# Modulated transformer block: sigmoid-based attention, gated convolution branch and gated MLP

A Trainium2 kernel in Tile, and a series of changes to it. Each change is traced through the code, then its result is given.

The kernel forms modulation columns from `ca`, normalises `x` and keeps the result as high and low F32R parts `hh` and `hl`, which fill the four `big` slots. Outside attention, a float32 product of such high and low parts is built from three F32R matmuls (high by high, high by low, low by high) that accumulate in one PSUM bank. Queries, keys, values and gates go to DRAM tiles; the gates and the MLP use seven-product block schemes on half-size operands. Attention then runs per head and row block, while the generator `fillers()` issues the convolution branch between its steps. Tile pools with a fixed number of slots per tag, together with the framework's tracking of reads and writes, order the engines.

## The inputs

The reference program's inputs, by name, type and shape:

~~~text
x: float32 [1, 1024, 1024]
c: float32 [1, 1024]
ada_w: float32 [1, 1024, 6144]
ada_b: float32 [1, 6144]
ln1_g: float32 [1, 1024]
w_in: float32 [1, 1024, 8192]
q_norm_g: float32 [1, 64]
k_norm_g: float32 [1, 64]
conv_w: float32 [1, 3, 1024]
w_branch_a: float32 [1, 1024, 1024]
w_branch_b: float32 [1, 1024, 1024]
w_out: float32 [1, 1024, 1024]
ln2_g: float32 [1, 1024]
w_ffn_gate: float32 [1, 1024, 2816]
w_ffn_up: float32 [1, 1024, 2816]
w_ffn_down: float32 [1, 2816, 1024]
~~~

## The kernel

This version passes the check below. Parts that the changes do not touch are left out, as marked.

~~~python
from contextlib import ExitStack
import numpy as np
import concourse.bass as bass
import concourse.tile as tile
from concourse import mybir
from concourse.masks import make_identity
F32 = mybir.dt.float32
F32R = mybir.dt.float32r
AF = mybir.ActivationFunctionType
ALU = mybir.AluOpType
AX = mybir.AxisListType
PSUM = bass.MemoryType.PSUM
DRAM = bass.MemoryType.DRAM
P = 128
T = 1024
D = 1024
KT = D // P
H = 16
DH = 64
HID = 2816
NWARM = 8
SECS = (2, 4, 3, 5)
NH = HID // P
EPS = 1e-6
def block_kernel(tc, x, x_t, cols, ada_1, ada_2, ada_row, w_qkv, w_cg, w_a, w_b, w_o, w_g, w_u, w_d, out):
    nc = tc.nc
    st = ExitStack()
    const = st.enter_context(tc.tile_pool(name="const", bufs=1, reuse_waits="tile"))
    bigp = st.enter_context(tc.tile_pool(name="bigp", bufs=1, reuse_waits="tile"))
    drp = st.enter_context(tc.tile_pool(name="drp", bufs=1, space=DRAM))
    uid = [0]
    def nm(s):
        uid[0] += 1
        return f"{s}_{uid[0]}"
    def big():
        return bigp.tile([P, KT, 512], F32R, tag="big", bufs=4, name=nm("big"))
    wps = [None, 0, 0]
    def open_w(name, nraw, n):
        es = ExitStack()
        wps[:] = [es.enter_context(tc.tile_pool(name=name, bufs=1, reuse_waits="tile")), nraw, n]
        return es
    def load_w(src):
        wp, nraw, bufs = wps
        raw = wp.tile([P, 1024], F32, tag="raw", bufs=nraw, name=nm("raw"))
        nc.sync.dma_start(raw, src)
        hi = wp.tile([P, 1024], F32R, tag="whi", bufs=bufs, name=nm("whi"))
        lo = wp.tile([P, 1024], F32R, tag="wlo", bufs=bufs, name=nm("wlo"))
        nc.scalar.activation(hi, raw, AF.Copy)
        nc.vector.tensor_tensor(out=lo, in0=raw, in1=hi.bitcast(F32), op=ALU.subtract)
        return hi, lo
    d_q = [drp.tile([KT, P, T], F32, name=f"d_q{e}") for e in range(2)]
    d_k = [drp.tile([KT, P, T], F32, name=f"d_k{e}") for e in range(2)]
    d_v = drp.tile([H, P, KT, P], F32, name="d_v")
    d_yb = [[drp.tile([P, KT, 512], F32, name=f"d_yb{e}{n}") for n in range(2)] for e in range(2)]
    d_ya = [[drp.tile([P, KT, 512], F32, name=f"d_ya{e}{n}") for n in range(2)] for e in range(2)]
    d_sga = drp.tile([KT, P, T], F32, name="d_sga")
    d_sgb = drp.tile([KT, P, T], F32, name="d_sgb")
    d_mb = drp.tile([KT, P, T], F32, name="d_mb")
    d_g = [drp.tile([P, D], F32, name=f"d_g{e}") for e in range(2)]
    d_x1 = drp.tile([KT, P, D], F32, name="d_x1")
    d_t = {q: drp.tile([P, 2, 4, 512], F32, name=f"d_t{q}") for q in (5, 4, 6, 3)}
    dm = const.tile([P, D], F32, name="dm")
# ... lines 63 to 65 left out
    ones = const.tile([P, P], F32, name="ones")
    nc.vector.memset(ones, 1.0)
    nhalf = const.tile([P, 8], F32, name="nhalf")
    nc.vector.memset(nhalf, -0.5)
    cst = const.tile([P, 82], F32, name="cst")
# ... lines 71 to 76 left out
    mod = const.tile([P, 4, 8], F32, name="mod")
    rqs = ExitStack()
    rqp = rqs.enter_context(tc.tile_pool(name="rqp", bufs=1, side="right", reuse_waits="tile"))
    rq = rqp.tile([P, 2, 8, H], F32, name="rq")
    def rstd_of(ss, scale, pool, w, r=None, eng=nc.gpsimd):
        m = pool.tile([P, 8], F32, tag="rs_m", bufs=3, name=nm("rs_m"))
        if r is None:
            r = pool.tile([P, 8], F32, tag="rs_r", bufs=3, name=nm("rs_r"))[:, :w]
        eng.tensor_scalar(out=m[:, :w], in0=ss, scalar1=scale, scalar2=EPS, op0=ALU.mult, op1=ALU.add)
        nc.gpsimd.tensor_tensor(out=r, in0=m[:, :w], in1=nhalf[:, :w], op=ALU.pow)
        return r
    def half_prod(ps, w, fh, fl):
        wh = w[0].rearrange("p (k m) -> p k m", k=4)
        wl = w[1].rearrange("p (k m) -> p k m", k=4)
        for k in range(4):
            nc.tensor.matmul(ps, wh[:, k, :], fh[:, k, :], start=(k == 0), stop=False)
            nc.tensor.matmul(ps, wh[:, k, :], fl[:, k, :], start=False, stop=False)
            nc.tensor.matmul(ps, wl[:, k, :], fh[:, k, :], start=False, stop=(k == 3))
    def tt(eng, out, a, b, op):
        eng.tensor_tensor(out=out, in0=a, in1=b, op=op)
    psA = ExitStack()
    pps = psA.enter_context(tc.tile_pool(name="psA", bufs=1, space=PSUM, reuse_waits="tile"))
    def ps_pj():
        return pps.tile([P, 512], F32, tag="pj", bufs=5, name=nm("pj"))
    def ps_tr():
        return pps.tile([P, 512], F32, tag="tr", bufs=2, name=nm("tr"))
    def ps_md():
        return pps.tile([P, 512], F32, tag="md", bufs=1, name=nm("md"))
    sw = open_w("wpa", 3, 6)
    def in_order(i0):
        prev = {}
        for i in nc.cur_bb.bb.instructions[i0:]:
            if i.engine in prev:
                tc.add_manual_dep(i, prev[i.engine].name,
                                  mybir.DependencyInfo(mybir.DependencyClass.NoSync, mybir.DependencyReason.DATA),
                                  reason="in_order")
            prev[i.engine] = i
    i0 = len(nc.cur_bb.bb.instructions)
    s1 = ExitStack()
    sp = s1.enter_context(tc.tile_pool(name="start", bufs=1, reuse_waits="tile"))
    csig = const.tile([P, 8], F32, name="csig")
    nc.scalar.activation(csig, ct, AF.Sigmoid)
    ca = const.tile([P, 8], F32, name="ca")
    nc.vector.tensor_tensor(out=ca, in0=ct, in1=csig, op=ALU.mult)
    xt = sp.tile([P, KT, T], F32, name="xt")
    sqb = bigp.tile([P, 4, T], F32, tag="big", bufs=4, name=nm("sqb"))
    adb = bigp.tile([P, 2, KT, 256], F32, tag="big", bufs=4, name=nm("adb"))
# ... lines 124 to 128 left out
    def load_ada(e):
        ad = adb[:, e] if e < 2 else sp.tile([P, KT, 256], F32, tag="ada", bufs=3, name=nm("ada"))
        nc.sync.dma_start(ad, ada_1[e])
        ads.append(ad)
    def load_wq(qt):
        wp, nraw, bufs = wps
        raw = wp.tile([P, 1024], F32, tag="raw", bufs=nraw, name=nm("raw"))
        nc.sync.dma_start(raw, w_qkv[0, qt])
        hi = wp.tile([P, 1024], F32R, tag="whi", bufs=bufs, name=nm("whi"))
        lo = wp.tile([P, 1024], F32R, tag="wlo", bufs=bufs, name=nm("wlo"))
        wraw.append(raw)
        wq.append((hi, lo))
    wraw = []
    def split_wq(k):
        cs = slice(k % 2 * 512, k % 2 * 512 + 512)
        hi, lo = wq[k // 2]
        nc.scalar.activation(hi[:, cs], wraw[k // 2][:, cs], AF.Copy)
        nc.gpsimd.tensor_tensor(out=lo[:, cs], in0=wraw[k // 2][:, cs], in1=hi[:, cs].bitcast(F32), op=ALU.subtract)
# ... lines 147 to 150 left out
    a1 = const.tile([P, 8], F32, name="a1")
    def mod_sums(e):
        ad = ads[e]
        acc = sp.tile([P, 256], F32, tag="acc", bufs=2, name=nm("acc"))
        accs[e] = acc
        nc.vector.tensor_scalar(out=acc, in0=ad[:, 0, :], scalar1=ca[:, 0:1], scalar2=None, op0=ALU.mult)
        yield
        for k in range(1, KT):
            nc.vector.scalar_tensor_tensor(out=acc, in0=ad[:, k, :], scalar=ca[:, k:k + 1], in1=acc,
                                           op0=ALU.mult, op1=ALU.add)
            yield
    accs = {}
    def mod_end(e):
        acc = accs.pop(e)
        ps = ps_md()
        for j in range(2):
            nc.tensor.matmul(ps[:, j:j + 1], acc[:, j * P:(j + 1) * P], ones[:, 0:1], start=True, stop=True)
        nc.vector.tensor_tensor(out=mod[:, 0:2, e], in0=ps[:, :2], in1=acol[:, 0:2, e], op=ALU.add)
        nc.vector.scalar_tensor_tensor(out=a1[:, e:e + 1], in0=mod[:, 1, e:e + 1], scalar=1.0,
                                       in1=ln1[:, e:e + 1], op0=ALU.add, op1=ALU.mult)
# ... lines 171 to 189 left out
    def bcast(n):
        for i in range(4):
            nc.tensor.matmul(rsp[n][:, i * P:(i + 1) * P], rts[n][:, i:i + 1].broadcast_to([P, P]), ident,
                             start=True, stop=True)
    rs = sp.tile([P, T], F32, name="rs")
    hh = [big() for n in range(2)]
    hl = [big() for n in range(2)]
    def mod_cols(m, acc, k0, kn):
        ps = ps_md()
        for j in range(kn):
            nc.tensor.matmul(ps[:, j:j + 1], acc[:, j * P:(j + 1) * P], ones[:, 0:1], start=True, stop=True)
        nc.vector.tensor_tensor(out=mod[:, m, k0:k0 + kn], in0=ps[:, :kn], in1=acol[:, m, k0:k0 + kn], op=ALU.add)
    def norm_x(k, n):
        src = xt[:, k, n * 512:(n + 1) * 512]
        nc.vector.tensor_tensor(out=src, in0=src, in1=rs[:, n * 512:(n + 1) * 512] if k else rsp[n], op=ALU.mult)
    def make_h(k, n):
        src = xt[:, k, n * 512:(n + 1) * 512]
        nc.scalar.activation(src, src, AF.Identity, scale=a1[:, k:k + 1], bias=mod[:, 0, k:k + 1])
        nc.scalar.activation(hh[n][:, k, :], src, AF.Copy)
        nc.gpsimd.tensor_tensor(out=hl[n][:, k, :], in0=src, in1=hh[n][:, k, :].bitcast(F32), op=ALU.subtract)
    def mm_tok(ps, i, w, k0, k1, parts=(0, 1, 2)):
        n, t0 = i // 4, (i % 4) * P
        for k in range(k0, k1):
            wh = w[k // 2][0][:, (k % 2) * 512:(k % 2) * 512 + 512]
            wl = w[k // 2][1][:, (k % 2) * 512:(k % 2) * 512 + 512]
            sh = hh[n][:, k, t0:t0 + P]
            sl = hl[n][:, k, t0:t0 + P]
            for q, (a, b) in enumerate(((sh, wh), (sh, wl), (sl, wh))):
                if q in parts:
                    nc.tensor.matmul(ps, a, b, start=(k == 0 and q == 0), stop=(k == KT - 1 and q == 2))
    NPRE = 7
    for _ in ms0:
        pass
    def sums(k):
        ms = mod_sums(k)
        for j in range(8):
            next(ms)
            if j in (3, 5):
                norm_x(k, j // 4)
            yield
# ... lines 230 to 242 left out
    NPRE = 7
    pss = [ps_pj() for i in range(5)] + [ps_tr() for i in range(2)]
    def real(k, i0, i1):
        for parts in ((0,), (1,), (2,)):
            for i in range(i0, i1):
                mm_tok(pss[i], i, wq, k, k + 1, parts)
# ... lines 249 to 271 left out
    ap = s2.enter_context(tc.tile_pool(name="pha", bufs=1, reuse_waits="tile"))
    s2b = ExitStack()
    mp = s2b.enter_context(tc.tile_pool(name="phm", bufs=1, side="right", reuse_waits="tile"))
    def side_work(a, b):
        while True:
            done = 0
            for g, n in ((a, 2), (b, 1)):
                for j in range(n):
                    try:
                        next(g)
                    except StopIteration:
                        done += 1
                        break
                    yield
            if done == 2:
                return
    def mods_later():
        for sec in SECS:
            acc = mp.tile([P, D], F32, tag="macc", bufs=2, name=nm("macc"))
            for k in range(8):
                ad = mp.tile([P, D], F32, tag="mada", bufs=2, name=nm("mada"))
                nc.scalar.dma_start(ad, ada_2[SECS.index(sec), k])
                if k == 0:
                    nc.vector.tensor_scalar(out=acc, in0=ad, scalar1=ca[:, k:k + 1], scalar2=None, op0=ALU.mult)
                else:
                    nc.vector.scalar_tensor_tensor(out=acc, in0=ad, scalar=ca[:, k:k + 1], in1=acc,
                                                   op0=ALU.mult, op1=ALU.add)
                yield
            yield
            yield
            if sec in (3, 4):
                mod_cols(sec - 1, acc, 0, 8)
            else:
                e = 0 if sec == 2 else 1
                gb_ = mp.tile([P, D], F32, tag="mgb", bufs=1, name=nm("mgb"))
                nc.scalar.dma_start(gb_, ada_row[e:e + 1, :].broadcast_to([P, D]))
                for n in range(2):
                    ps = ps_md()
                    nc.tensor.matmul(ps, ones, acc[:, n * 512:(n + 1) * 512], start=True, stop=True)
                    nc.vector.tensor_tensor(out=gb_[:, n * 512:(n + 1) * 512], in0=ps,
                                            in1=gb_[:, n * 512:(n + 1) * 512], op=ALU.add)
                nc.scalar.dma_start(d_g[e], gb_)
            yield
    def factors():
        for j in range(4):
            b = [[mp.tile([P, 512], F32, tag=f"tb{e}{n}", bufs=1, name=nm("tb")) for n in range(2)] for e in range(2)]
            for e in range(2):
                for n in range(2):
                    tt(nc.gpsimd, b[e][n], hh[n][:, 4 * e + j, :].bitcast(F32), hl[n][:, 4 * e + j, :].bitcast(F32), ALU.add)
                yield
            tt(nc.gpsimd, b[0][1], b[0][1], b[0][0], ALU.subtract)
            tt(nc.gpsimd, b[1][1], b[1][1], b[0][1], ALU.subtract)
            yield
            tt(nc.gpsimd, b[0][0], b[1][1], b[0][0], ALU.subtract)
            tt(nc.gpsimd, b[1][0], b[1][0], b[1][1], ALU.subtract)
            yield
            for q, t in ((5, b[1][1]), (4, b[0][1]), (6, b[0][0]), (3, b[1][0])):
                ts = mp.tile([P, 2, 512], F32R, tag="ts", bufs=2, name=nm("ts"))
                nc.scalar.activation(ts[:, 0], t, AF.Copy)
                tt(nc.vector, ts[:, 1], t, ts[:, 0].bitcast(F32), ALU.subtract)
                nc.scalar.dma_start(d_t[q][:, :, j, :], ts.bitcast(F32))
                if q in (4, 3):
                    yield
    ml = side_work(mods_later(), factors())
    def finish_qk(ps, i, ch, is_k):
        sq = ap.tile([P, 512], F32, tag="qsq", bufs=2, name=nm("qsq"))
        nc.scalar.activation(sq, ps, AF.Square)
        ss = ap.tile([P, 8], F32, tag="qss", bufs=3, name=nm("qss"))
        nc.vector.tensor_reduce(out=ss, in_=sq.rearrange("p (h d) -> p h d", d=DH), op=ALU.add, axis=AX.X)
        qn = ap.tile([P, 512], F32, tag="qn", bufs=3, name=nm("qn"))
        if is_k:
            r = rstd_of(ss, 1.0 / DH, ap, 8)
            nc.vector.tensor_tensor(out=qn.rearrange("p (h d) -> p h d", d=DH),
                                    in0=ps.rearrange("p (h d) -> p h d", d=DH),
                                    in1=r.unsqueeze(2).broadcast_to([P, 8, DH]), op=ALU.mult)
        else:
            nc.scalar.activation(qn, ps, AF.Copy)
            rstd_of(ss, 1.0 / DH, ap, 8, rq[:, 0, i, 8 * ch:8 * ch + 8])
            nc.gpsimd.tensor_scalar(out=rq[:, 1, i, 8 * ch:8 * ch + 8], in0=rq[:, 0, i, 8 * ch:8 * ch + 8],
                                    scalar1=-1.0, scalar2=None, op0=ALU.mult)
        yield
        tr = ps_tr()
        for j in range(4):
            nc.tensor.transpose(tr[:, j * P:(j + 1) * P], qn[:, j * P:(j + 1) * P], ident)
        g = kgc if is_k else qgc
        dst = d_k if is_k else d_q
        hi = ap.tile([P, 512], F32R, tag="qhi", bufs=3, name=nm("qhi"))
        lo = ap.tile([P, 512], F32R, tag="qlo", bufs=3, name=nm("qlo"))
        nc.scalar.activation(hi, tr, AF.Identity, scale=g)
        nc.vector.scalar_tensor_tensor(out=lo, in0=tr, scalar=g, in1=hi.bitcast(F32), op0=ALU.mult, op1=ALU.subtract)
        for e, t in ((0, hi), (1, lo)):
            nc.scalar.dma_start(dst[e][4 * ch:4 * ch + 4, :, i * P:(i + 1) * P].rearrange("j p t -> p j t"),
                                t.rearrange("p (j t) -> p j t", j=4).bitcast(F32))
    def finish_v(ps, i, ch):
        vs = ap.tile([P, 8, P], F32R, tag="vs", bufs=2, name=nm("vs"))
        pv = ps.rearrange("p (h d) -> p h d", d=DH)
        nc.scalar.activation(vs[:, :, :DH], pv, AF.Copy)
        nc.vector.tensor_tensor(out=vs[:, :, DH:], in0=pv, in1=vs[:, :, :DH].bitcast(F32), op=ALU.subtract)
        nc.scalar.dma_start(d_v[8 * ch:8 * ch + 8, :, i, :].rearrange("h p d -> p h d"), vs.bitcast(F32))
    GR, NG = 3, 3
    tails, nml = [], 0
    for cc in range(6):
        kind, ch = cc // 2, cc % 2
        w = wq if cc == 0 else [load_w(w_qkv[cc, j]) for j in range(4)]
        for i in ((5, 6, 0, 1, 2, 3, 4, 7) if cc == 0 else range(8)):
            if cc == 0 and i < NPRE:
                ps = pss[i]
                mm_tok(ps, i, w, 7, 8)
            else:
                ps = ps_pj()
                mm_tok(ps, i, w, 0, 8)
            while len(tails) >= 2:
                next(tails.pop(0), None)
            if kind < 2:
                tails.append(finish_qk(ps, i, ch, kind == 1))
                next(tails[-1])
            else:
                finish_v(ps, i, ch)
            if cc > 0:
                while nml < 70 / 36 * ((cc - 1) * 8 + i + 1):
                    nml += 1
                    next(ml, None)
            if (cc, i) == (5, 4):
                for _ in ml:
                    pass
                s2b.close()
                gws = ExitStack()
                gw = gws.enter_context(tc.tile_pool(name="wpg", bufs=1, side="right", reuse_waits="tile"))
# ... lines 400 to 405 left out
    pps = psG.enter_context(tc.tile_pool(name="psG", bufs=1, space=PSUM, reuse_waits="tile"))
    sg_ = ExitStack()
    gp = sg_.enter_context(tc.tile_pool(name="phg1", bufs=1, reuse_waits="tile"))
    def g_bank():
        return pps.tile([P, 512], F32, tag="e", bufs=8, name=nm("e"))
    def g_raw(src):
        raw = gw.tile([P, 1024], F32, tag="raw", bufs=GR, name=nm("raw"))
        nc.sync.dma_start(raw, src)
        return raw
    def g_split(src):
        hi = gw.tile([P, 512], F32R, tag="whi", bufs=8, name=nm("whi"))
        lo = gw.tile([P, 512], F32R, tag="wlo", bufs=8, name=nm("wlo"))
        nc.scalar.activation(hi, src, AF.Copy)
        tt(nc.vector, lo, src, hi.bitcast(F32), ALU.subtract)
        return hi, lo
    ft = {q: gp.tile([P, 2, 4, 512], F32R, name=f"ft{q}") for q in (5, 4, 6, 3)}
    fac = {0: (hh[0][:, 0:4], hl[0][:, 0:4]), 1: (hh[0][:, 4:8], hl[0][:, 4:8]), 2: (hh[1][:, 4:8], hl[1][:, 4:8])}
    for q, t in ft.items():
        fac[q] = (t[:, 0], t[:, 1])
    def g_prod(w, q):
        ps = g_bank()
        half_prod(ps, w, *fac[q])
        return ps
    gates = [(sec, dst, j) for sec, dst in ((4, d_sgb), (3, d_sga)) for j in range(4)]
    pre = {}
    def first_two(g):
        sec, _, j = gates[g]
        raw = g_raw(w_cg[sec, j])
        return g_prod(g_split(raw[:, :512]), 0), g_prod(g_split(raw[:, 512:]), 1), raw
    for g in range(NG):
        pre[g] = first_two(g)[:2]
    for q, t in ft.items():
        nc.sync.dma_start(t.bitcast(F32), d_t[q])
    for g, (sec, dst, j) in enumerate(gates):
        p1, p2, raw = (*pre[g], g_raw(w_cg[sec, j])) if g in pre else first_two(g)
        raw2 = g_raw(w_cg[sec, j + 4])
        a11, a12, a21, a22 = raw[:, :512], raw[:, 512:], raw2[:, :512], raw2[:, 512:]
        s1, s2_, s3, s4 = (gp.tile([P, 512], F32, tag=f"ws{q}", bufs=1, name=nm("ws")) for q in range(4))
        tt(nc.gpsimd, s3, a11, a21, ALU.subtract)
# ... lines 445 to 447 left out
        c11, c21, c12, c22 = (gp.tile([P, 512], F32, tag=f"c{q}", bufs=2, name=nm("c")) for q in range(4))
        def put(c, m, n):
            nc.scalar.activation(c, c, AF.Sigmoid)
            nc.scalar.dma_start(dst[m, :, n * 512:(n + 1) * 512], c)
        nc.scalar.activation(c11, p1, AF.Copy)
        p6 = g_prod(g_split(s2_), 5)
        tt(nc.vector, c21, p6, c11, ALU.add)
        tt(nc.vector, c11, p2, c11, ALU.add)
        put(c11, j, 0)
        p5 = g_prod(g_split(s1), 4)
        tt(nc.vector, c12, p5, c21, ALU.add)
        p7 = g_prod(g_split(s3), 6)
        tt(nc.vector, c22, p7, c12, ALU.add)
        put(c22, j + 4, 1)
        tt(nc.vector, c21, p7, c21, ALU.add)
        p3 = g_prod(g_split(s4), 2)
        tt(nc.vector, c12, p3, c12, ALU.add)
        put(c12, j, 1)
        p4 = g_prod(g_split(a22), 3)
        tt(nc.vector, c21, p4, c21, ALU.add)
        put(c21, j + 4, 0)
# ... lines 469 to 472 left out
    pps = psB.enter_context(tc.tile_pool(name="psB", bufs=1, space=PSUM, reuse_waits="tile"))
    sw = open_w("wpb", 2, 3)
    fpool = ExitStack()
    fp = fpool.enter_context(tc.tile_pool(name="phf", bufs=1, reuse_waits="tile"))
    fqpool = ExitStack()
    fq = fqpool.enter_context(tc.tile_pool(name="phg", bufs=1, reuse_waits="tile"))
    s3 = ExitStack()
    bp = s3.enter_context(tc.tile_pool(name="phb", bufs=1, reuse_waits="tile"))
    NPT = 2
    pts = [bp.tile([P, D + 1], F32, name=f"pt{j}") for j in range(NPT)]
    for pt in pts:
        nc.gpsimd.memset(pt[:, D:D + 1], 0.0)
    def att_load(h):
        pr, e0 = h // 2, (h % 2) * DH
        if e0 == 0:
            skl = bp.tile([P, T], F32R, tag="skl", bufs=1, name=nm("skl"))
            nc.sync.dma_start(skl.bitcast(F32), d_k[1][pr])
            hd["skl"] = skl
        sqt = bp.tile([P, T], F32R, tag="sq", bufs=2, name=nm("sqt"))
        skh = bp.tile([P, T], F32R, tag="skh", bufs=2, name=nm("skh"))
        vt = bp.tile([P, KT, P], F32R, tag="vt", bufs=2, name=nm("vt"))
        for e in range(2):
            r0 = e * DH if e0 == 0 else DH - e * DH
            nc.sync.dma_start(sqt[r0:r0 + DH].bitcast(F32), d_q[e][pr, e0:e0 + DH, :])
            nc.sync.dma_start(skh[e * DH:(e + 1) * DH].bitcast(F32), d_k[0][pr, e0:e0 + DH, :])
# ... lines 498 to 502 left out
    def att_scores(h, i):
# ... lines 504 to 506 left out
        off = D - n
        pt = pts[(h * 8 + i) % NPT]
        sg = bp.tile([P, D], F32, tag="sg", bufs=NSG, name=nm("sg"))
        sgs[h, i] = sg
        for s0 in range(0, n, 512):
            m = min(512, n - s0)
            z = pps.tile([P, 512], F32, tag="z", bufs=NZ, name=nm("z"))
            nc.tensor.matmul(z[:, :m], sqt[:, i * P:(i + 1) * P], skh[:, s0:s0 + m], start=True, stop=False)
            nc.tensor.matmul(z[:, :m], sqt[e0:e0 + DH, i * P:(i + 1) * P], skl[e0:e0 + DH, s0:s0 + m], start=False, stop=True)
            nc.scalar.activation(pt[:, off + s0:off + s0 + m], z[:, :m], AF.Sigmoid, scale=rq[:, 1, i, h:h + 1])
            nc.scalar.activation(sg[:, s0:s0 + m], z[:, :m], AF.Sigmoid, scale=rq[:, 0, i, h:h + 1])
            if s0 + m < n:
# ... lines 519 to 524 left out
    def att_trans(h, i):
        sg = sgs.pop((h, i))
        for b0 in range(0, i + 1, 4):
            nb = min(4, i + 1 - b0)
            key = (h, i // 2, b0 // 4)
            if key not in ats:
                ats[key] = (bp.tile([P, 4, 256], F32R, tag="ath", bufs=3, name=nm("ath")),
                            bp.tile([P, 4, 256], F32R, tag="atl", bufs=3, name=nm("atl")))
            th, tl = ats[key]
            tr = pps.tile([P, 512], F32, tag="tr", bufs=NTR, name=nm("tr"))
# ... lines 535 to 542 left out
    def att_av(h, g):
        pr, e0 = h // 2, (h % 2) * DH
        vt = hd[h][3]
        o = pps.tile([P, 256], F32, tag="o", bufs=1, name=nm("o"))
# ... lines 547 to 551 left out
        tmp = bp.tile([DH, 256], F32, tag="otmp", bufs=1, name=nm("otmp"))
        yv = bp.tile([DH, 256], F32, tag="oy", bufs=2, name=nm("oy"))
        yh = bp.tile([DH, 256], F32R, tag="oyh", bufs=1, name=nm("oyh"))
        yl = bp.tile([DH, 256], F32R, tag="oyl", bufs=1, name=nm("oyl"))
# ... lines 556 to 563 left out
    NZ, NTR, NPJ, DAV, KQ = 3, 2, 2, 2, 2
    NSG = 2
# ... lines 566 to 580 left out
    def ps_f():
        return pps.tile([P, 512], F32, tag="pj", bufs=NPJ, name=nm("pj"))
    def mm_ch(ps, w, ah, al, k0=0, k1=KT):
        wh = w[0].rearrange("p (k m) -> p k m", k=KT)
        wl = w[1].rearrange("p (k m) -> p k m", k=KT)
        for k in range(k0, k1):
            nc.tensor.matmul(ps, wh[:, k, :], ah[:, k, :], start=(k == 0), stop=False)
            nc.tensor.matmul(ps, wh[:, k, :], al[:, k, :], start=False, stop=False)
            nc.tensor.matmul(ps, wl[:, k, :], ah[:, k, :], start=False, stop=(k == KT - 1))
    def fillers():
        for m in range(KT):
            u = fq.tile([P, T + 2], F32, tag="u", bufs=1, name=nm("u"))
# ... lines 593 to 595 left out
            for n in range(2):
                ps = ps_f()
                for kk in range(0, KT, KQ):
                    if kk:
                        yield 0.65 * KQ
                    mm_ch(ps, w, hh[n], hl[n], kk, kk + KQ)
                cs_ = fq.tile([P, 512], F32, tag="cc", bufs=2, name=nm("cc"))
                nc.scalar.activation(cs_, ps, AF.Copy)
                cs.append(cs_)
                yield 0.65 * KQ
            w = load_w(w_cg[2, m])
            for n in range(2):
                ps = ps_f()
                for kk in range(0, KT, KQ):
                    if kk:
                        yield 0.65 * KQ
                    mm_ch(ps, w, hh[n], hl[n], kk, kk + KQ)
                nc.vector.tensor_tensor(out=u[:, 2 + n * 512:514 + n * 512], in0=ps, in1=cs[n], op=ALU.mult)
                yield 0.65 * KQ
            w = load_w(w_cg[0, m])
            for n in range(2):
                y = fp.tile([P, 512], F32, tag="st", bufs=3, name=nm("cy"))
# ... lines 618 to 620 left out
                nc.vector.scalar_tensor_tensor(out=y, in0=u[:, s:s + 512], scalar=cw[:, m, 0:1], in1=y, op0=ALU.mult, op1=ALU.add)
                ps = ps_f()
                for kk in range(0, KT, KQ):
                    if kk:
                        yield 0.65 * KQ
                    mm_ch(ps, w, hh[n], hl[n], kk, kk + KQ)
                yb = y
                nc.vector.tensor_tensor(out=yb, in0=ps, in1=y, op=ALU.mult)
                yh = fq.tile([P, 512], F32R, tag="ybh", bufs=2, name=nm("ybh"))
                yl = fq.tile([P, 512], F32R, tag="ybl", bufs=2, name=nm("ybl"))
                nc.scalar.activation(yh, yb, AF.Copy)
                nc.gpsimd.tensor_tensor(out=yl, in0=yb, in1=yh.bitcast(F32), op=ALU.subtract)
                nc.scalar.dma_start(d_yb[0][n][:, m, :], yh.bitcast(F32))
                nc.scalar.dma_start(d_yb[1][n][:, m, :], yl.bitcast(F32))
                yield 0.65 * KQ
        yh, yl = [], []
        for n in range(2):
# ... lines 638 to 641 left out
        for m in range(KT):
            w = load_w(w_b[m])
            for n in range(2):
                sb = fp.tile([P, 512], F32, tag="sgi", bufs=2, name=nm("sgi"))
                nc.sync.dma_start(sb, d_sgb[m, :, n * 512:(n + 1) * 512])
                ps = ps_f()
                for kk in range(0, KT, KQ):
                    if kk:
                        yield 0.65 * KQ
                    mm_ch(ps, w, yh[n], yl[n], kk, kk + KQ)
                mb = fp.tile([P, 512], F32, tag="st", bufs=3, name=nm("mb"))
                nc.vector.tensor_tensor(out=mb, in0=ps, in1=sb, op=ALU.mult)
                nc.scalar.dma_start(d_mb[m, :, n * 512:(n + 1) * 512], mb)
                yield 0.65 * KQ
    FILL = 4 * 16 * 5.2
    ATT = sum((i + 1) * 0.2175 + (i % 2) * (i + 1) * 0.22 for i in range(8)) * H
    fl = fillers()
    ta = tf = 0.0
    ratio = (FILL - 40.0) / ATT
    for ca_ in attention():
        ta += ca_
# ... lines 663 to 674 left out
    wx = swx.enter_context(tc.tile_pool(name="wpx", bufs=1, side="right", reuse_waits="tile"))
    w_pre = []
    def preload_wo():
        for j in range(2):
            raw = wx.tile([P, 1024], F32, tag="raw", bufs=1, name=nm("raw"))
            cn = 1024 - 512 * j
            nc.sync.dma_start(raw[:, :cn], w_o[0, j, :, :cn])
            for k in range(2 - j):
                hi = wx.tile([P, 512], F32R, tag="whi", bufs=3, name=nm("whi"))
                lo = wx.tile([P, 512], F32R, tag="wlo", bufs=3, name=nm("wlo"))
                nc.scalar.activation(hi, raw[:, k * 512:(k + 1) * 512], AF.Copy)
                nc.vector.tensor_tensor(out=lo, in0=raw[:, k * 512:(k + 1) * 512], in1=hi.bitcast(F32), op=ALU.subtract)
                w_pre.append((hi, lo))
    s4 = ExitStack()
    cp = s4.enter_context(tc.tile_pool(name="phc", bufs=1, reuse_waits="tile"))
    yah = [cp.tile([P, KT, 512], F32R, name=f"yah{n}") for n in range(2)]
    yal = [cp.tile([P, KT, 512], F32R, name=f"yal{n}") for n in range(2)]
# ... lines 692 to 696 left out
    for m in range(KT):
# ... lines 698 to 700 left out
        for n in range(2):
            sa = fp.tile([P, 512], F32, tag="sgi", bufs=2, name=nm("sgi"))
            nc.sync.dma_start(sa, d_sga[m, :, n * 512:(n + 1) * 512])
            mb = fp.tile([P, 512], F32, tag="st", bufs=3, name=nm("mb"))
# ... lines 705 to 719 left out
    pps = psD.enter_context(tc.tile_pool(name="psD", bufs=1, space=PSUM, reuse_waits="tile"))
    sw = ExitStack()
    wp = sw.enter_context(tc.tile_pool(name="wpd", bufs=1, reuse_waits="tile"))
    s6 = ExitStack()
    dp = s6.enter_context(tc.tile_pool(name="phd", bufs=1, reuse_waits="tile"))
    def bank():
        return pps.tile([P, 512], F32, tag="e", bufs=8, name=nm("e"))
    def load_raw(src):
        raw = wp.tile([P, 1024], F32, tag="raw", bufs=3, name=nm("raw"))
        nc.sync.dma_start(raw, src)
        return raw
    def split(src):
        hi = wp.tile([P, 512], F32R, tag="whi", bufs=9, name=nm("whi"))
        lo = wp.tile([P, 512], F32R, tag="wlo", bufs=9, name=nm("wlo"))
        nc.scalar.activation(hi, src, AF.Copy)
        nc.vector.tensor_tensor(out=lo, in0=src, in1=hi.bitcast(F32), op=ALU.subtract)
        return hi, lo
    g1b = dp.tile([P, D], F32, name="g1b")
    nc.scalar.dma_start(g1b, d_g[0])
    a2 = const.tile([P, 8], F32, name="a2")
    nc.vector.scalar_tensor_tensor(out=a2, in0=mod[:, 3, :], scalar=1.0, in1=ln2, op0=ALU.add, op1=ALU.mult)
    def split_big(dh, dl, src):
        for k in range(0, 4, 2):
            nc.scalar.activation(dh[:, k:k + 2], src[:, k:k + 2], AF.Copy)
            nc.vector.tensor_tensor(out=dl[:, k:k + 2], in0=src[:, k:k + 2], in1=dh[:, k:k + 2].bitcast(F32),
                                    op=ALU.subtract)
# ... lines 746 to 764 left out
    for ch in range(2):
# ... lines 766 to 769 left out
        if ch == 1:
            swx.close()
            s5 = ExitStack()
            hp = s5.enter_context(tc.tile_pool(name="phh", bufs=1, side="right", reuse_waits="tile"))
            h2t = {q: hp.tile([P, 4, 512], F32, name=f"h2b{q}") for q in ("01", "11", "t2", "00", "10")}
# ... lines 775 to 777 left out
        for i in range(8):
            n, t0 = i // 4, (i % 4) * P
            xi = dp.tile([P, 512], F32, tag="xr", bufs=3, name=nm("xr"))
            nc.scalar.dma_start(xi, x[i * P:(i + 1) * P, cs])
            ps = bank()
            for k in range(KT):
                nc.tensor.matmul(ps, mh[n][:, k, t0:t0 + P], w[k][0], start=(k == 0), stop=False)
                nc.tensor.matmul(ps, mh[n][:, k, t0:t0 + P], w[k][1], start=False, stop=False)
                nc.tensor.matmul(ps, mlo[n][:, k, t0:t0 + P], w[k][0], start=False, stop=(k == KT - 1))
            tm = dp.tile([P, 512], F32, tag="tm", bufs=2, name=nm("tm"))
            nc.vector.tensor_tensor(out=tm, in0=ps, in1=g1b[:, cs], op=ALU.mult)
# ... lines 789 to 792 left out
            x1 = dp.tile([P, D], F32, tag="x1", bufs=2, name=nm("x1"))
# ... lines 794 to 796 left out
            ss = dp.tile([P, 1], F32, tag="ss", bufs=3, name=nm("ss"))
            xn = dp.tile([P, D], F32, tag="xn", bufs=2, name=nm("xn"))
# ... lines 799 to 801 left out
            if tails:
                norm2_tail(*tails.pop())
            tails.append((i, xn))
            if i == 5:
                bh, bl = big(), big()
                for e in range(2):
                    split_big(bh[:, 4 * e:4 * e + 4], bl[:, 4 * e:4 * e + 4], h2b[e][0])
    rh = [bh[:, 0:4], bh[:, 4:8], None, None, None, None, None]
    rl = [bl[:, 0:4], bl[:, 4:8], None, None, None, None, None]
    NJ = NH // 2
    def prod(ps, w, q):
        half_prod(ps, w, rh[q], rl[q])
    pre = {}
    for key, src in (((0, 0), w_g), ((0, 1), w_u), ((1, 0), w_g)):
        raw = load_raw(src[key[0]])
        ps = bank()
        prod(ps, split(raw[:, :512]), 0)
        p2 = bank()
        prod(p2, split(raw[:, 512:]), 1)
        if tails:
            norm2_tail(*tails.pop())
        pre[key] = (ps, p2)
    def wsum(j, e, src, eng):
        raw = load_raw(src[j])
        a11, a12 = raw[:, :512], raw[:, 512:]
        if (j, e) in pre:
            p1, p2 = pre[j, e]
        else:
            p1, p2 = bank(), bank()
            prod(p1, split(a11), 0)
            prod(p2, split(a12), 1)
        raw2 = load_raw(src[j + NJ])
        a21, a22 = raw2[:, :512], raw2[:, 512:]
        if (j, e) == (0, 0):
            s1, s2, s3, s4 = a21, wp.tile([P, 512], F32, name="s2"), a11, a12
        else:
            s1, s2, s3, s4 = (cp.tile([P, 512], F32, tag=f"ws{q}", bufs=1, name=nm("ws")) for q in range(4))
        tt(eng, s3, a11, a21, ALU.subtract)
        tt(eng, s2, a22, s3, ALU.subtract)
        tt(eng, s1, a21, a22, ALU.add)
        tt(eng, s4, a12, s2, ALU.subtract)
        return p1, p2, s1, s2, s3, s4, a22
    first = wsum(0, 0, w_g, nc.vector)
    s6.close()
    s6 = ExitStack()
    ep = s6.enter_context(tc.tile_pool(name="phe", bufs=1, reuse_waits="tile"))
    th, tl = big(), big()
    rh[4], rh[5], rl[4], rl[5] = th[:, 4:8], th[:, 0:4], tl[:, 4:8], tl[:, 0:4]
    for q in (6, 2, 3):
        rh[q] = ep.tile([P, 4, 512], F32R, name=f"rh{q}")
        rl[q] = ep.tile([P, 4, 512], F32R, name=f"rl{q}")
    split_big(rh[5], rl[5], t2f)
    split_big(rh[4], rl[4], h2b[0][1])
    nc.gpsimd.tensor_tensor(out=h2b[0][0], in0=t2f, in1=h2b[0][0], op=ALU.subtract)
    split_big(rh[2], rl[2], h2b[1][1])
    split_big(rh[6], rl[6], h2b[0][0])
    nc.vector.tensor_tensor(out=h2b[1][0], in0=h2b[1][0], in1=t2f, op=ALU.subtract)
    split_big(rh[3], rl[3], h2b[1][0])
    s5.close()
    s7 = ExitStack()
    cp = s7.enter_context(tc.tile_pool(name="phc2", bufs=1, side="right", reuse_waits="tile"))
    def ct(tag, bufs):
        return cp.tile([P, 512], F32, tag=tag, bufs=bufs, name=nm(tag))
    def strassen(j, e, src):
        p1, p2, s1, s2, s3, s4, a22 = first if (j, e) == (0, 0) else wsum(j, e, src, nc.gpsimd)
        c11, c21, c12, c22 = (ct(f"c{q}{e}", 1) for q in range(4))
        nc.scalar.activation(c11, p1, AF.Copy)
        p6 = bank()
        prod(p6, split(s2), 5)
        tt(nc.vector, c21, p6, c11, ALU.add)
        tt(nc.vector, c11, p2, c11, ALU.add)
        p5 = bank()
        prod(p5, split(s1), 4)
# ... lines 875 to 886 left out
    d_f = {(q, j): drp.tile([P, 1024], F32, name=f"d_f{q}_{j}") for q in range(7) for j in range(NJ)}
    def put_f(q, j, src):
        fs = cp.tile([P, 2, 512], F32R, tag="fs", bufs=3, name=nm("fs"))
        nc.scalar.activation(fs[:, 0], src, AF.Copy)
        tt(nc.vector, fs[:, 1], src, fs[:, 0].bitcast(F32), ALU.subtract)
        (nc.gpsimd if j == NJ - 1 else nc.scalar).dma_start(d_f[q, j], fs.rearrange("p a t -> p (a t)").bitcast(F32))
# ... lines 893 to 916 left out
    e2 = s8.enter_context(tc.tile_pool(name="phe2", bufs=1, reuse_waits="tile"))
    wd = [bigp.tile([P, 4, 1024], F32, tag="big", bufs=4, name=nm("wd")) for n in range(4)]
    wd = [w_[:, n, :] for w_ in wd for n in range(4)] + [e2.tile([P, 1024], F32, name=nm("wdx")) for n in range(2 * NJ - 16)]
    def get_f(q, j):
        f = e2.tile([P, 2, 512], F32R, tag="f", bufs=6, name=nm("f"))
        last_f[0] = nc.sync.dma_start(f.rearrange("p a t -> p (a t)").bitcast(F32), d_f[q, j])
        return f
    last_f = [None]
    ftiles = {}
    def load_wd(ht, ch):
        cs = slice(ch * 512, ch * 512 + 512)
        nc.sync.dma_start(wd[ht][:, cs], w_d[ht * P:(ht + 1) * P, cs])
# ... lines 929 to 932 left out
    g2b = e2.tile([P, D], F32, name="g2b")
    u2t = [e2.tile([P, 512], F32, name=f"u2t{t}") for t in range(4)]
    vt = [e2.tile([P, 512], F32, name=f"vt{t}") for t in range(4)]
    def down(ps, q, rhs, last=False):
        def mm(t, j, f, w):
            sh, sl = f[:, 0, t * P:(t + 1) * P], f[:, 1, t * P:(t + 1) * P]
            nc.tensor.matmul(ps[t], sh, w[0], start=(j == 0), stop=False)
            nc.tensor.matmul(ps[t], sh, w[1], start=False, stop=False)
            nc.tensor.matmul(ps[t], sl, w[0], start=False, stop=(j == NJ - 1))
# ... lines 942 to 956 left out
    def finish(src, add, n, t, ch):
        cs = slice(ch * 512, ch * 512 + 512)
        i = 4 * n + t
        xo = e2.tile([P, 512], F32, tag="xo", bufs=2, name=nm("xo"))
        nc.sync.dma_start(xo, d_x1[i, :, cs])
        o = e2.tile([P, 512], F32, tag="o", bufs=2, name=nm("o"))
        tt(nc.vector, o, src, add, ALU.add)
        tt(nc.vector, o, o, g2b[:, cs], ALU.mult)
        tt(nc.gpsimd, o, o, xo, ALU.add)
        nc.sync.dma_start(out[i * P:(i + 1) * P, cs], o)
# ... lines 967 to 977 left out
    def r_t2(j):
        t2 = e2.tile([P, 512], F32, tag="t2", bufs=2, name=nm("t2"))
        tt(nc.gpsimd, R0[j][:, c1], R0[j][:, c1], R0[j][:, c0], ALU.subtract)
        tt(nc.gpsimd, t2, R1[j][:, c1], R0[j][:, c1], ALU.subtract)
        tt(nc.vector, R0[j][:, c0], t2, R0[j][:, c0], ALU.subtract)
        tt(nc.vector, R1[j][:, c0], R1[j][:, c0], t2, ALU.subtract)
        return t2
    p3 = [e2.tile([P, 512], F32, name=f"p3{t}") for t in range(4)]
# ... lines 986 to 1004 left out
    for t in range(4):
        xo = e2.tile([P, 512], F32, tag="xo", bufs=2, name=nm("xo"))
# ... lines 1007 to 1018 left out
def kernel(x, c, ada_w, ada_b, ln1_g, w_in, q_norm_g, k_norm_g, conv_w,
# ... lines 1020 to 1022 left out
    def cc(a):
        return np.ascontiguousarray(np.asarray(a))
    def tcols(w):
        return cc(np.asarray(w).reshape(KT, P, -1, P).transpose(2, 1, 0, 3).reshape(-1, P, KT * P))
    def rows(w):
        return cc(np.asarray(w).reshape(4, 2, P, -1, 512).transpose(3, 0, 2, 1, 4).reshape(-1, 4, P, 1024))
# ... lines 1029 to 1032 left out
    consts = np.concatenate([
# ... lines 1034 to 1036 left out
        np.tile(np.asarray(q_norm_g)[0], 2).reshape(P, 1), np.tile(np.asarray(k_norm_g)[0], 2).reshape(P, 1)], axis=1)
# ... lines 1038 to 1055 left out
    for n, a in arrays.items():
        aps[n] = nc.dram_tensor(n, a.shape, mybir.dt.from_np(a.dtype), kind="ExternalInput").ap()
    aps["out"] = nc.dram_tensor("out", (T, D), F32, kind="ExternalOutput").ap()
# ... lines 1059 to 1063 left out
~~~

## The check

Each version is built for the chip and then run in the instruction-level simulator with its race detector on. The run must end, and the outputs must be finite and agree with the reference within bounds. A version can fail by a data race (a PSUM bank conflict among them), a semaphore race, a deadlock, NaN or inf, wrong values, a read of memory that it has not written, or a refusal by the build. The simulator fills memory that was never written with NaN and refuses most reads of bytes that still belong to an earlier tile. Tile gives a tile its slot at its first write; tiles of one tag take their slots in the order in which the code first writes them, while other ready work may be reordered; a deadlock over slots is found when the kernel is built.

## Change 1, to the kernel above

~~~diff
--- before.py
+++ after.py
@@ -368,7 +368,7 @@
         nc.scalar.activation(vs[:, :, :DH], pv, AF.Copy)
         nc.vector.tensor_tensor(out=vs[:, :, DH:], in0=pv, in1=vs[:, :, :DH].bitcast(F32), op=ALU.subtract)
         nc.scalar.dma_start(d_v[8 * ch:8 * ch + 8, :, i, :].rearrange("h p d -> p h d"), vs.bitcast(F32))
-    GR, NG = 3, 3
+    GR = 2
     tails, nml = [], 0
     for cc in range(6):
         kind, ch = cc // 2, cc % 2
@@ -431,13 +431,15 @@
     def first_two(g):
         sec, _, j = gates[g]
         raw = g_raw(w_cg[sec, j])
-        return g_prod(g_split(raw[:, :512]), 0), g_prod(g_split(raw[:, 512:]), 1), raw
-    for g in range(NG):
-        pre[g] = first_two(g)[:2]
+        pre[g] = (g_prod(g_split(raw[:, :512]), 0), g_prod(g_split(raw[:, 512:]), 1), raw)
+    for g in range(GR):
+        first_two(g)
     for q, t in ft.items():
         nc.sync.dma_start(t.bitcast(F32), d_t[q])
     for g, (sec, dst, j) in enumerate(gates):
-        p1, p2, raw = (*pre[g], g_raw(w_cg[sec, j])) if g in pre else first_two(g)
+        if g not in pre:
+            first_two(g)
+        p1, p2, raw = pre.pop(g)
         raw2 = g_raw(w_cg[sec, j + 4])
         a11, a12, a21, a22 = raw[:, :512], raw[:, 512:], raw2[:, :512], raw2[:, 512:]
         s1, s2_, s3, s4 = (gp.tile([P, 512], F32, tag=f"ws{q}", bufs=1, name=nm("ws")) for q in range(4))
~~~

The change keeps the `raw` tile of each precomputed gate in `pre` instead of loading it again, precomputes `GR` gates rather than `NG`, and sets `GR` to 2. Two things are to be checked: whether `raw2` can get a slot of the `raw` tag while tiles held in `pre` await their last reads, and whether each gate takes its own `p1`, `p2` and `raw` from `pre`.

`g_raw` takes tag `raw` of pool `wpg` with `bufs=GR`, now two slots. The precompute runs `first_two(0)` and `first_two(1)`. Each loads one `raw` and keeps it in `pre`, so both slots are taken. Gate 0 then pops its tuple and calls `raw2 = g_raw(w_cg[sec, j + 4])`, the third first write of the tag.

Gate 0's `raw` still has a read to come: `tt(nc.gpsimd, s3, a11, a21, ALU.subtract)`, where `a11` is its left half and `a21` lies in `raw2`. The subtraction needs the load of `raw2`, the load needs a slot, and gate 0's slot is held until the subtraction has run. Gate 1's `raw` waits for the same read one iteration later, against its own `raw2`, whose first write comes after gate 0's in the tag's order. Two slots are held, neither can be returned, and one is wanted.

The bookkeeping is right: `pre[g]` is keyed by gate, and `pre.pop(g)` returns that gate's two banks and tile. The slots alone close the circle.

Verdict: it deadlocks.

Result: the version deadlocked.

~~~text
DeadlockException: Deadlock detected!
Tile raw_503_2830 (needed by I-2831, InstDMACopy from kernel.py::413) is waiting for a slot of tag 'raw' of pool 'wpg' (bufs=2); all of that tag's slots are held by raw_489_2754, raw_496_2790.
If the tiles on a line above must be live at the same time, raise bufs= for their tag or give some of them another tag.
  line 1061, in kernel: with tile.TileContext(nc, schedule_with_timeline_sim=True) as tc:
~~~

## Change 2, to the kernel above

~~~diff
--- before.py
+++ after.py
@@ -312,27 +312,7 @@
                                             in1=gb_[:, n * 512:(n + 1) * 512], op=ALU.add)
                 nc.scalar.dma_start(d_g[e], gb_)
             yield
-    def factors():
-        for j in range(4):
-            b = [[mp.tile([P, 512], F32, tag=f"tb{e}{n}", bufs=1, name=nm("tb")) for n in range(2)] for e in range(2)]
-            for e in range(2):
-                for n in range(2):
-                    tt(nc.gpsimd, b[e][n], hh[n][:, 4 * e + j, :].bitcast(F32), hl[n][:, 4 * e + j, :].bitcast(F32), ALU.add)
-                yield
-            tt(nc.gpsimd, b[0][1], b[0][1], b[0][0], ALU.subtract)
-            tt(nc.gpsimd, b[1][1], b[1][1], b[0][1], ALU.subtract)
-            yield
-            tt(nc.gpsimd, b[0][0], b[1][1], b[0][0], ALU.subtract)
-            tt(nc.gpsimd, b[1][0], b[1][0], b[1][1], ALU.subtract)
-            yield
-            for q, t in ((5, b[1][1]), (4, b[0][1]), (6, b[0][0]), (3, b[1][0])):
-                ts = mp.tile([P, 2, 512], F32R, tag="ts", bufs=2, name=nm("ts"))
-                nc.scalar.activation(ts[:, 0], t, AF.Copy)
-                tt(nc.vector, ts[:, 1], t, ts[:, 0].bitcast(F32), ALU.subtract)
-                nc.scalar.dma_start(d_t[q][:, :, j, :], ts.bitcast(F32))
-                if q in (4, 3):
-                    yield
-    ml = side_work(mods_later(), factors())
+    ml = mods_later()
     def finish_qk(ps, i, ch, is_k):
         sq = ap.tile([P, 512], F32, tag="qsq", bufs=2, name=nm("qsq"))
         nc.scalar.activation(sq, ps, AF.Square)
~~~

The change removes `factors()` and makes `ml` the generator `mods_later()` alone, without `side_work`. Two things are to be checked: whether `mods_later()` still issues all its writes to `mod` and `d_g` before `s2b.close()` under the `nml` pacing and the final drain, and whether every `d_t[q]` that is loaded into `ft` has been written before that load.

`mods_later()` yields eight times in its `k` loop, twice after it and once at the end: 11 per section, 44 over `SECS`. The pacing reaches `70 / 36 * 37`, so 72 calls of `next(ml, None)`, by `(cc, i) == (5, 4)`, and `for _ in ml` then drains whatever is left. Only after that comes `s2b.close()`. The writes to `mod` and both `d_g[e]` are therefore all issued, and the `None` default makes the surplus calls harmless.

`d_t` holds four DRAM tiles of `[P, 2, 4, 512]`, for `q` in 5, 4, 6, 3. The line that stored them, `nc.scalar.dma_start(d_t[q][:, :, j, :], ts.bitcast(F32))`, stood in `factors()`, one slice per `j`, and the diff deletes it with the function. The load `nc.sync.dma_start(t.bitcast(F32), d_t[q])` remains and reads each tile whole, starting with `q` = 5.

That first load finds memory that was never written, which the simulator has filled with NaN. On a chip, `ft` would receive whatever HBM held, and the products of `g_prod` with factors 5, 4, 6 and 3 would be wrong.

Verdict: it produces NaN or inf.

Result: the version produced NaN or inf.

~~~text
NonfiniteError: d_t5_82 has 524288 nan elements, 100%
~~~

## Change 3, to the kernel above

~~~diff
--- before.py
+++ after.py
@@ -478,7 +478,7 @@
     fq = fqpool.enter_context(tc.tile_pool(name="phg", bufs=1, reuse_waits="tile"))
     s3 = ExitStack()
     bp = s3.enter_context(tc.tile_pool(name="phb", bufs=1, reuse_waits="tile"))
-    NPT = 2
+    NPT = 3
     pts = [bp.tile([P, D + 1], F32, name=f"pt{j}") for j in range(NPT)]
     for pt in pts:
         nc.gpsimd.memset(pt[:, D:D + 1], 0.0)
@@ -633,6 +633,19 @@
                 nc.scalar.dma_start(d_yb[0][n][:, m, :], yh.bitcast(F32))
                 nc.scalar.dma_start(d_yb[1][n][:, m, :], yl.bitcast(F32))
                 yield 0.65 * KQ
+        for sec, dst in ((4, d_sgb), (3, d_sga)):
+            for m in range(KT):
+                w = load_w(w_cg[sec, m])
+                for n in range(2):
+                    ps = ps_f()
+                    for kk in range(0, KT, KQ):
+                        if kk:
+                            yield 0.65 * KQ
+                        mm_ch(ps, w, hh[n], hl[n], kk, kk + KQ)
+                    s = fp.tile([P, 512], F32, tag="st", bufs=3, name=nm("sgo"))
+                    nc.scalar.activation(s, ps, AF.Sigmoid)
+                    nc.scalar.dma_start(dst[m, :, n * 512:(n + 1) * 512], s)
+                    yield 0.65 * KQ
         yh, yl = [], []
         for n in range(2):
             yh.append(big())
~~~

The change raises `NPT` to 3 and adds to `fillers()` a loop that computes the gates of sections 4 and 3 directly and stores them to `d_sgb` and `d_sga`. Two things are to be checked: whether the third `pt` tile fits in SBUF beside the open pools, and whether the added loop reads intact `hh` and `hl` and stores correct gates before `d_sgb` and `d_sga` are loaded.

Each `pt` is `[P, D + 1]` in F32, 4100 bytes per partition, so three take 12 KiB. The other printed tiles of `phb` take 65 KiB, the `big` slots 64, `wpb` 32, `phf` 10, `phg` 16, and the printed const tiles with `rq` about 6. The sum is about 205 KiB, under the roughly 208 KiB that the Trainium skill's page "SBUF — State Buffer" leaves usable. The memset loop covers every tile in `pts`, and each `att_scores` call writes columns `off` to `D - 1` itself.

`hh` and `hl` fill all four `big` slots, and the next `big()` in `fillers()` follows the added loop, so both are intact while `mm_ch` reads them. `mm_ch` sums eight blocks of `w_cg[sec, m]` against token half `n`. The earlier pass stores at the same indices: `c11` is `p1` plus `p2`, the two four-block halves of that sum.

The 2 × 8 × 2 stores replace gates that `put` had already stored with the same gates, within rounding. The `d_sgb` loads come later in the same generator, and tracked dependencies order the overlapping stores and loads. The `d_sga` loads stand after the attention loop; since the old and the new gates agree, they get the right values on either side of the added stores.

Verdict: it passes the check.

Result: the version passed the check.
